# One block: gated mixing, linear recurrence, squared-ReLU MLP, final norm

A Trainium2 kernel in Tile, and a series of changes to it. Each change is traced through the code, then its result is given.

The kernel streams weights from HBM through the pool `wp`: `item` hands out one `[P, UB * P]` block at a time, already split into a rounded part `hi` and a remainder `lo`, so that fp32 products become several float32r matmuls. The mixing phase keeps its activations in `tp` and `xp` and walks `ORDER`, with epilogues on ScalarE, VectorE and GpSimd delayed by `later` and run by `tick`. The feed-forward phase, once those pools are closed, opens `mp`, `pd`, `pe` and `pu`, and runs the down projection as seven products per chunk, whose operand sums are formed in `dn_raw` and `a_`, mostly in place. Each product is added into the residual tiles `xk`, and `last` squares and normalises them once the last chunk reaches them. The scheduler records every read and write in code order and derives the semaphores and slot waits from that.

## The inputs

The reference program's inputs, by name, type and shape:

~~~text
x: float32 [1, 512, 1024]
norm_mix_g: float32 [1, 1024]
w_in: float32 [1, 1024, 6656]
conv_w: float32 [1, 4, 1280]
conv_b: float32 [1, 1280]
lru_w_a: float32 [1, 20, 64, 64]
lru_b_a: float32 [1, 20, 64]
lru_w_x: float32 [1, 20, 64, 64]
lru_b_x: float32 [1, 20, 64]
lru_lambda: float32 [1, 1280]
sgu_ln_g: float32 [1, 1024]
sgu_ln_b: float32 [1, 1024]
sgu_w_s: float32 [1, 8, 128, 128]
sgu_b_s: float32 [1, 8, 128]
w_branch_a: float32 [1, 1280, 1024]
w_branch_b: float32 [1, 1024, 1024]
w_out: float32 [1, 1024, 1024]
norm_ffn_g: float32 [1, 1024]
w_up: float32 [1, 1024, 4096]
w_down: float32 [1, 4096, 1024]
final_norm_g: float32 [1024]
~~~

## The kernel

This version passes the check below.

~~~python
from contextlib import ExitStack
import numpy as np
import concourse.bass as bass
import concourse.tile as tile
from concourse import mybir
from concourse.masks import make_identity
from concourse._compat import with_exitstack
F32 = mybir.dt.float32
F32R = mybir.dt.float32r
AF = mybir.ActivationFunctionType
ALU = mybir.AluOpType
P = 128
T = 512
D = 1024
KT = D // P
R = 1280
RT = R // P
NB = T // P
G = 8
FF = 4096
NCH = 4
FT = FF // NCH // P
EPS = 1e-6
UB = 8
WARM = 10
ORDER = (
    "gb0 x0 gb1 g0 gb2 x1 gb3 g1 gb4 x2 bb0 g2 bb1 x3 gb5 g3 bb2 x4 gb6 g4 bb3 x5 gb7 g5 bb4 x6 ga0 g6 "
    "bb5 x7 ga1 g7 bb6 x8 ga2 g8 bb7 x9 ga3 g9 ga4 ga5 ga6 ga7 ba0 ba1 ba2 ba3 ba4 ba5 ba6 ba7"
)
ORDER = [(s[:-1], int(s[-1])) for s in ORDER.split()]
C_GMIX = 0
C_GFFN = C_GMIX + KT
C_CW = C_GFFN + KT
C_CB = C_CW + 4 * RT
C_BA = C_CB + RT
C_BX = C_BA + RT
C_LAM = C_BX + RT
C_BS = C_LAM + RT
NPAR = C_BS + G
PRODUCTS = ("p1", "p2", "p5", "p6", "p3", "p7", "p4")
HK = KT // 2
HT = T // 2
AHEAD = 120
def mlp_steps():
    steps = [("up", 0, j) for j in range(FT)]
    for c in range(NCH):
        more = [("up", c + 1, j) for j in range(FT)] if c + 1 < NCH else []
        for q in PRODUCTS:
            steps.append(("dn", c, q))
            steps += more[:1]
            more = more[1:]
        steps += more
    return steps
@with_exitstack
def trunk(ctx: ExitStack, tc: tile.TileContext, xT, wall, wdn, lruw, wsT, par, ln, out):
    nc = tc.nc
    n_units = wall.shape[0]
    const = ctx.enter_context(tc.tile_pool(name="const", bufs=1))
    wp = ctx.enter_context(tc.tile_pool(name="wp", bufs=3))
    ps_stack = ExitStack()
    ps = ps_stack.enter_context(tc.tile_pool(name="ps", bufs=8, space=bass.MemoryType.PSUM, reuse_waits="tile"))
    x_stack, t_stack = ExitStack(), ExitStack()
    xp = x_stack.enter_context(tc.tile_pool(name="xp", bufs=24, side="right", reuse_waits="tile"))
    tp = t_stack.enter_context(tc.tile_pool(name="tp", bufs=54, reuse_waits="tile"))
    def t2(name, dt=F32, shape=None):
        return tp.tile(shape or [P, T], dt, tag="t2", name=name)
    def tx(name, dt=F32):
        return xp.tile([P, T], dt, tag="tx", name=name)
    def psum(name):
        return ps.tile([P, T], F32, tag="ps", name=name)
    par_sb = const.tile([P, NPAR], F32, name="par_sb")
    def pc(i):
        return par_sb[:, i : i + 1]
    ones = const.tile([P, P], F32, name="ones")
    nc.vector.memset(ones, 1.0 / D)
    warm = psum("warm")
    for _ in range(WARM):
        nc.tensor.matmul(warm[:, 0:P], ones, ones, start=True, stop=True)
    eps_t = const.tile([P, 1], F32, name="eps_t")
    nc.vector.memset(eps_t, EPS)
    first_table = const.tile([P, 1], F32, name="first_table")
    nc.scalar.activation(first_table, eps_t, AF.Sqrt)
    def split(src, hi, lo, scale=None):
        if scale is None:
            nc.scalar.activation(hi, src, AF.Copy)
            nc.vector.tensor_tensor(out=lo, in0=src, in1=hi.bitcast(F32), op=ALU.subtract)
        else:
            nc.scalar.activation(hi, src, AF.Copy, scale=scale)
            nc.vector.scalar_tensor_tensor(
                out=lo, in0=src, scalar=scale, in1=hi.bitcast(F32), op0=ALU.mult, op1=ALU.subtract
            )
    def parts(name, src, scale=None, shape=None, new=None):
        if new is None:
            hi, lo = t2(f"{name}h", F32R, shape), t2(f"{name}l", F32R, shape)
        else:
            hi, lo = new(f"{name}h", F32R), new(f"{name}l", F32R)
        split(src, hi, lo, scale)
        return hi, lo
    now = [0]
    due = {}
    mp = [None]
    def later(n, fn):
        due.setdefault(now[0] + n, []).append(fn)
    def tick():
        now[0] += 1
        for fn in due.pop(now[0], []):
            fn()
    n_first = n_units - NCH * FT
    items = [("u", u) for u in range(n_first)]
    steps = mlp_steps()
    for s in steps:
        if s[0] == "up":
            items.append(("u", n_first + s[1] * FT + s[2]))
        else:
            items += [("d", s[1], s[2], h) for h in range(2)]
    raws, ready, summed = {}, {}, set()
    dn_raw = {}
    pos = [0]
    def load_item(n, pieces=1):
        if n >= len(items) or items[n][0] != "u" or n in raws:
            return
        u = items[n][1]
        raws[n] = wp.tile([P, UB * P], F32, tag="wraw", name=f"wraw{u}")
        w = UB * P // pieces
        for i in range(pieces):
            nc.sync.dma_start(out=raws[n][:, i * w : (i + 1) * w], in_=wall[u][:, i * w : (i + 1) * w])
    def load_down(c, j):
        if c >= NCH:
            return
        q, h = ("b11", "b21", "b12", "b22")[j // 2], j % 2
        t = dn_raw[c, q, h] = mp[0].tile([P, 2 * T], F32, tag="raw", name=f"raw{c}{q}{h}", bufs=8)
        nc.sync.dma_start(out=t, in_=wdn[c, j])
    def sum_item(n):
        if n >= len(items) or items[n][0] != "d" or n in summed:
            return
        summed.add(n)
        _, c, q, h = items[n]
        terms = {
            "p5": ("b12", "b12", "b11"), "p6": ("b12", "b22", "b12"), "p7": ("b11", "b12", "b11"), "p4": ("b21", "b21", "b12")
        }.get(q)
        if terms:
            out_, in0, in1 = (dn_raw[c, x, h] for x in terms)
            nc.vector.tensor_tensor(out=out_, in0=in0, in1=in1, op=ALU.subtract)
    def split_item(n, pieces=1):
        if n >= len(items) or n in ready:
            return
        hi = wp.tile([P, UB * P], F32R, tag="whi", name=f"whi{n}")
        lo = wp.tile([P, UB * P], F32R, tag="wlo", name=f"wlo{n}")
        if items[n][0] == "u":
            src = raws.pop(n)
        else:
            _, c, q, h = items[n]
            sum_item(n)
            src = dn_raw[c, {"p1": "b11", "p2": "b21", "p5": "b12", "p6": "b12", "p3": "b22", "p7": "b11", "p4": "b21"}[q], h]
        w = UB * P // pieces
        for i in range(pieces):
            sl = slice(i * w, (i + 1) * w)
            split(src[:, sl], hi[:, sl], lo[:, sl])
        ready[n] = (hi, lo)
    def item():
        n = pos[0]
        pos[0] += 1
        ready.pop(n - 1, None)
        ahead = 3
        for i in range(ahead):
            split_item(n + i)
        for i in range(ahead, ahead + 2):
            sum_item(n + i)
        for i in range(ahead, 6):
            load_item(n + i)
        return ready[n]
    block = [UB, None]
    def blocks(n=1):
        if block[0] == UB:
            block[:] = [0, item()]
        sl = slice(block[0] * P, (block[0] + n) * P)
        block[0] += n
        return block[1][0][:, sl], block[1][1][:, sl]
    def mm3(acc, lhs, rhs, start, stop):
        nc.tensor.matmul(acc, lhs[0], rhs[0], start=start, stop=False)
        nc.tensor.matmul(acc, lhs[0], rhs[1], start=False, stop=False)
        nc.tensor.matmul(acc, lhs[1], rhs[0], start=False, stop=stop)
    def col_tile(name, mov):
        acc = psum(name)
        n = len(mov)
        for k in range(n):
            mm3(acc, blocks(), mov[k], k == 0, k == n - 1)
        return acc
    xts = [t2(f"xt{k}") for k in range(KT)]
    def load_x(k):
        nc.sync.dma_start(out=xts[k], in_=xT[k])
    nc.sync.dma_start(out=par_sb, in_=par)
    load_x(0)
    load_item(0, 2)
    load_x(1)
    load_x(2)
    load_item(1)
    load_x(3)
    load_x(4)
    load_item(2)
    for k in range(5, KT):
        load_x(k)
    xg = [None] * KT
    ssq = t2("ssq")
    def x_in(k):
        xg[k] = parts(f"xg{k}", xts[k], pc(C_GMIX + k), new=tx)
    def x_sq(k):
        if k == 0:
            nc.gpsimd.tensor_tensor(out=ssq, in0=xts[k], in1=xts[k], op=ALU.mult)
        else:
            sq = t2(f"sq{k}")
            nc.scalar.activation(sq, xts[k], AF.Square)
            nc.gpsimd.tensor_tensor(out=ssq, in0=ssq, in1=sq, op=ALU.add)
    with tc.manual_schedule():
        x_in(0)
        split_item(0, 2)
    r_tok = const.tile([P, NB], F32, name="r_tok")
    r_b = const.tile([P, T], F32, name="r_b")
    def rms_in():
        ms_t = psum("ms_t")
        for b in range(NB):
            nc.tensor.matmul(
                ms_t[:, 2 * b : 2 * b + 2], ssq[:, b * P : (b + 1) * P], ones[:, 0:2], start=True, stop=True
            )
        ms_b = psum("ms_b")
        nc.tensor.matmul(ms_b, ones, ssq, start=True, stop=True)
        nc.scalar.activation(
            r_tok, ms_t[:, 0 : 2 * NB].rearrange("p (b c) -> p b c", c=2)[:, :, 0], AF.Sqrt, bias=eps_t
        )
        nc.scalar.activation(r_b, ms_b, AF.Sqrt, bias=eps_t)
        nc.vector.reciprocal(r_tok, r_tok)
        nc.vector.reciprocal(r_b, r_b)
    def tok_half(name, h, mid=None):
        acc = [psum(f"{name}{h}_{b}") for b in range(NB)]
        for k in range(KT):
            if mid is not None:
                mid(k)
            w = blocks(4)
            for i, (wi, xi) in enumerate(((0, 0), (1, 0), (0, 1))):
                for b in range(NB):
                    nc.tensor.matmul(
                        acc[b], xg[k][xi][:, b * P : (b + 1) * P], w[wi],
                        start=k == 0 and i == 0, stop=k == KT - 1 and i == 2,
                    )
            if k % 2:
                tick()
        return acc
    def first(k):
        if k + 1 < KT:
            x_in(k + 1)
        if k < 6:
            x_sq(k)
        if k == 4:
            x_sq(6)
            x_sq(7)
        if k == KT - 1:
            rms_in()
    v_t = [[t2(f"v{b}_{h}") for h in range(2)] for b in range(NB)]
    u_t = [[tx(f"u{b}_{h}") for h in range(2)] for b in range(NB)]
    stats = const.tile([P, NB, 2, 6], F32, name="stats")
    mv = const.tile([P, NB, 2], F32, name="mv")
    rstd = const.tile([P, NB], F32, name="rstd")
    def v_out(h, acc):
        for b in range(NB):
            nc.scalar.activation(v_t[b][h], acc[b], AF.Gelu_apprx_tanh, scale=r_tok[:, b : b + 1])
            nc.vector.bn_stats(out=stats[:, b, h, :], in_=v_t[b][h])
    def v_stats():
        for b in range(NB):
            nc.vector.bn_aggr(out=mv[:, b, :], in_=stats[:, b, :, :].rearrange("p a c -> p (a c)"))
        nc.scalar.activation(rstd, mv[:, :, 1], AF.Sqrt, bias=eps_t)
        nc.vector.reciprocal(rstd, rstd)
    def u_out(h, acc):
        for b in range(NB):
            nc.scalar.activation(u_t[b][h], acc[b], AF.Gelu_apprx_tanh, scale=r_tok[:, b : b + 1])
    ln_sb = [[None, None], [None, None]]
    ws = []
    lw = []
    ident = const.tile([P, P], F32, name="ident")
    def side_loads():
        for i in range(2):
            for h in range(2):
                t = ln_sb[i][h] = t2(f"ln{i}_{h}")
                nc.scalar.dma_start(out=t, in_=ln[i : i + 1, h * T : (h + 1) * T].partition_broadcast(P))
        make_identity(nc, ident)
    def ws_in(i):
        raw = t2(f"wsr{i}")
        nc.scalar.dma_start(out=raw, in_=wsT[:, i * T : (i + 1) * T])
        nc.gpsimd.memset(raw.rearrange("p (g t) -> p g t", t=P)[64:128, :, 0:64], 0.0)
        later(1, lambda: ws.append(parts(f"ws{i}", raw)))
    def lw_in(i):
        raw = t2(f"lwr{i}")
        nc.scalar.dma_start(out=raw, in_=lruw[:, i * T : (i + 1) * T])
        later(1, lambda: lw.append(parts(f"lw{i}", raw)))
    def lru_block(j, n):
        s = (j % 2) * 2 + n
        return tuple(a[:, s * P : (s + 1) * P] for a in lw[j // 2])
    sp = const.tile([P, RT], F32, name="sp")
    ea = const.tile([P, RT], F32, name="ea")
    q = const.tile([P, RT], F32, name="q")
    q2 = const.tile([P, RT], F32, name="q2")
    cneg = const.tile([P, RT], F32, name="cneg")
    cpos = const.tile([P, RT], F32, name="cpos")
    def decay():
        lam = wp.tile([P, RT], F32, tag="wraw", name="lam")
        nc.sync.dma_start(out=lam, in_=par[:, C_LAM : C_LAM + RT])
        nc.scalar.activation(ea, lam, AF.Abs)
        nc.scalar.activation(ea, ea, AF.Exp, scale=-1.0)
        nc.vector.tensor_scalar(out=q, in0=ea, scalar1=2.0, scalar2=None, op0=ALU.add)
        nc.vector.reciprocal(q, q)
        nc.vector.tensor_tensor(out=q, in0=q, in1=ea, op=ALU.mult)
        nc.vector.tensor_tensor(out=q2, in0=q, in1=q, op=ALU.mult)
        nc.vector.memset(sp, 1.0 / 17.0)
        for n in range(15, 0, -2):
            nc.vector.tensor_tensor(out=sp, in0=sp, in1=q2, op=ALU.mult)
            nc.vector.tensor_scalar(out=sp, in0=sp, scalar1=1.0 / n, scalar2=None, op0=ALU.add)
        nc.vector.tensor_tensor(out=sp, in0=sp, in1=q, op=ALU.mult)
        nc.vector.tensor_scalar(out=q, in0=lam, scalar1=-1.0, scalar2=0.0, op0=ALU.mult, op1=ALU.max)
        nc.vector.scalar_tensor_tensor(out=sp, in0=sp, scalar=2.0, in1=q, op0=ALU.mult, op1=ALU.add)
        nc.vector.tensor_scalar(out=cneg, in0=sp, scalar1=-8.0, scalar2=None, op0=ALU.mult)
        nc.vector.tensor_scalar(out=cpos, in0=sp, scalar1=8.0, scalar2=None, op0=ALU.mult)
    vn = {}
    def norm_v(g):
        h, c0 = divmod(g * P, T)
        t = t2(f"vn{g}", F32, [P, NB, P])
        for b in range(NB):
            nc.vector.tensor_scalar(
                out=t[:, b, :], in0=v_t[b][h][:, c0 : c0 + P], scalar1=mv[:, b, 0:1], scalar2=rstd[:, b : b + 1],
                op0=ALU.subtract, op1=ALU.mult,
            )
        gl, bl = (ln_sb[i][h][:, c0 : c0 + P].unsqueeze(1).broadcast_to([P, NB, P]) for i in range(2))
        nc.vector.tensor_tensor(out=t, in0=t, in1=gl, op=ALU.mult)
        nc.vector.tensor_tensor(out=t, in0=t, in1=bl, op=ALU.add)
        vn[g] = parts(f"vn{g}", t, None, [P, NB, P])
    yb = [None] * G
    def mix(g):
        h, c0 = divmod(g * P, T)
        wg = tuple(a[:, (g % 4) * P : (g % 4 + 1) * P] for a in ws[g // 4])
        acc = psum(f"mix{g}")
        mm3(acc, wg, vn.pop(g), True, True)
        ybt = t2(f"ybt{g}", F32, [P, NB, P])
        for b in range(NB):
            nc.vector.scalar_tensor_tensor(
                out=ybt[:, b, :], in0=acc[:, b * P : (b + 1) * P], scalar=pc(C_BS + g),
                in1=u_t[b][h][:, c0 : c0 + P], op0=ALU.add, op1=ALU.mult,
            )
        def turn():
            tr = psum(f"ybT{g}")
            for b in range(NB):
                nc.tensor.transpose(tr[:, b * P : (b + 1) * P], ybt[:, b, :], ident)
            yb[g] = parts(f"yb{g}", tr)
        later(2, turn)
    acc = tok_half("v", 0, first)
    v_out(0, acc)
    later(1, side_loads)
    later(2, decay)
    later(3, lambda: ws_in(0))
    acc = tok_half("v", 1)
    v_out(1, acc)
    v_stats()
    for g in range(G):
        later(1 + g - g // 4, lambda g=g: norm_v(g))
    later(1, lambda: ws_in(1))
    later(5, lambda: lw_in(0))
    acc = tok_half("u", 0)
    u_out(0, acc)
    acc = tok_half("u", 1)
    u_out(1, acc)
    for g in range(G):
        later(1 + g, lambda g=g: mix(g))
    h_t, ya = [None] * RT, [None] * RT
    def x_out(j, acc):
        xrp = tp.tile([P, T + 4], F32, tag="xrp", name=f"xrp{j}", bufs=2)
        nc.gpsimd.memset(xrp[:, 0:4], 0.0)
        nc.vector.tensor_tensor(out=xrp[:, 4:], in0=acc, in1=r_b, op=ALU.mult)
        xr = t2(f"xr{j}")
        nc.vector.tensor_scalar(
            out=xr, in0=xrp[:, 1 : 1 + T], scalar1=pc(C_CW + j), scalar2=pc(C_CB + j), op0=ALU.mult, op1=ALU.add
        )
        for k in range(1, 4):
            nc.vector.scalar_tensor_tensor(
                out=xr, in0=xrp[:, 1 + k : 1 + k + T], scalar=pc(C_CW + k * RT + j), in1=xr, op0=ALU.mult, op1=ALU.add
            )
        ya_, yb_ = t2(f"xra{j}", F32R), t2(f"xrb{j}", F32R)
        lo_h, hi_h = slice(0, 64), slice(64, P)
        nc.scalar.activation(ya_[lo_h], xr[lo_h], AF.Copy)
        nc.scalar.activation(yb_[hi_h], xr[hi_h], AF.Copy)
        nc.vector.tensor_tensor(out=ya_[hi_h], in0=xr[lo_h], in1=ya_[lo_h].bitcast(F32), op=ALU.subtract)
        nc.vector.tensor_tensor(out=yb_[lo_h], in0=xr[hi_h], in1=yb_[hi_h].bitcast(F32), op=ALU.subtract)
        xs = (ya_, yb_)
        if j % 2 == 0 and j + 2 < RT:
            lw_in(j // 2 + 1)
        later(4, lambda: lru_gates(j, xr, xs))
    def lru_gates(j, xr, xs):
        acc = [psum(f"gate{j}_{n}") for n in range(2)]
        for n in range(2):
            w = lru_block(j, n)
            nc.tensor.matmul(acc[n], w[0], xs[n], start=True, stop=False)
            nc.tensor.matmul(acc[n], w[1], xs[n], start=False, stop=True)
        rg, ig = t2(f"rg{j}"), t2(f"ig{j}")
        lo_h, hi_h = slice(0, 64), slice(64, P)
        for dst, n, src, o, c in (
            (rg, 0, lo_h, lo_h, C_BA), (rg, 1, hi_h, hi_h, C_BA), (ig, 0, hi_h, lo_h, C_BX), (ig, 1, lo_h, hi_h, C_BX)
        ):
            nc.scalar.activation(dst[o], acc[n][src], AF.Sigmoid, bias=par_sb[o, c + j : c + j + 1])
        a, s, w = t2(f"a{j}"), t2(f"s{j}"), t2(f"w{j}")
        nc.scalar.activation(a, rg, AF.Exp, scale=cneg[:, j : j + 1])
        nc.scalar.activation(s, rg, AF.Tanh, scale=cpos[:, j : j + 1])
        nc.scalar.activation(w, a, AF.Square)
        nc.gpsimd.tensor_tensor(out=ig, in0=ig, in1=xr, op=ALU.mult)
        later(1, lambda: lru_norm(j, ig, a, s, w))
    def lru_norm(j, ig, a, s, w):
        nc.vector.scalar_tensor_tensor(out=w, in0=w, scalar=1.0, in1=s, op0=ALU.add, op1=ALU.mult)
        nc.scalar.activation(w, w, AF.Sqrt)
        later(1, lambda: lru_scan(j, ig, a, w))
    def lru_scan(j, ig, a, w):
        nc.vector.tensor_tensor(out=w, in0=w, in1=ig, op=ALU.mult)
        h_t[j] = t2(f"h{j}")
        nc.vector.tensor_tensor_scan(out=h_t[j], data0=a, data1=w, initial=0.0, op0=ALU.mult, op1=ALU.add)
    def g_out(j, acc):
        gr = t2(f"gr{j}")
        nc.vector.tensor_tensor(out=gr, in0=acc, in1=r_b, op=ALU.mult)
        nc.scalar.activation(gr, gr, AF.Gelu_apprx_tanh)
        def prod():
            nc.vector.tensor_tensor(out=gr, in0=gr, in1=h_t[j], op=ALU.mult)
            ya[j] = parts(f"ya{j}", gr)
        later(5, prod)
    sig = {}
    mg = [None] * KT
    def gate_out(kind, j, acc):
        gs = sig[kind, j] = t2(f"{kind}s{j}")
        nc.vector.tensor_tensor(out=gs, in0=acc, in1=r_b, op=ALU.mult)
        nc.scalar.activation(gs, gs, AF.Sigmoid)
    def branch_b_out(j, acc):
        gs = sig["gb", j]
        nc.vector.tensor_tensor(out=gs, in0=acc, in1=gs, op=ALU.mult)
    def branch_a_out(j, acc):
        gs = sig["ga", j]
        nc.vector.tensor_tensor(out=gs, in0=acc, in1=gs, op=ALU.mult)
        nc.vector.tensor_tensor(out=gs, in0=gs, in1=sig["gb", j], op=ALU.add)
        mg[j] = parts(f"mg{j}", gs)
    for kind, j in ORDER:
        acc = col_tile(f"{kind}{j}", {"bb": yb, "ba": ya}.get(kind, xg))
        if kind == "x":
            x_out(j, acc)
        elif kind == "g":
            g_out(j, acc)
        elif kind == "bb":
            branch_b_out(j, acc)
        elif kind == "ba":
            branch_a_out(j, acc)
        else:
            gate_out(kind, j, acc)
        tick()
    x_stack.close()
    x2p = ctx.enter_context(tc.tile_pool(name="x2p", bufs=24, side="right", reuse_waits="tile"))
    def t2x(name, dt=F32):
        return x2p.tile([P, T], dt, tag="t2x", name=name)
    x2, x2g = [], []
    ssq2 = t2("ssq2")
    for j in range(KT):
        xt = t2x(f"xres{j}")
        nc.scalar.dma_start(out=xt, in_=xT[j])
        acc = col_tile(f"o{j}", mg)
        nc.vector.tensor_tensor(out=xt, in0=acc, in1=xt, op=ALU.add)
        x2g.append(parts(f"x2{j}", xt, pc(C_GFFN + j), new=t2x))
        x2.append(xt)
        if j == 0:
            nc.scalar.activation(ssq2, xt, AF.Square)
        else:
            sq = t2(f"sqb{j}")
            nc.scalar.activation(sq, xt, AF.Square)
            nc.gpsimd.tensor_tensor(out=ssq2, in0=ssq2, in1=sq, op=ALU.add)
        tick()
    r2_b = const.tile([P, T], F32, name="r2_b")
    def rms_ffn():
        ms2 = pe.tile([P, T], F32, tag="e", name="ms2")
        nc.tensor.matmul(ms2, ones, ssq2, start=True, stop=True)
        nc.scalar.activation(r2_b, ms2, AF.Sqrt, bias=eps_t)
        nc.vector.reciprocal(r2_b, r2_b)
    later(1, rms_ffn)
    xk = [[None, None] for _ in range(NB)]
    def turn_x2(b, h):
        tr = pe.tile([P, T], F32, tag="e", name=f"x2T{b}_{h}")
        for i in range(HK):
            nc.tensor.transpose(tr[:, i * P : (i + 1) * P], x2[h * HK + i][:, b * P : (b + 1) * P], ident)
        xk[b][h] = mp[0].tile([P, T], F32, tag="xk", name=f"xk{b}_{h}", bufs=2 * NB)
        nc.scalar.activation(xk[b][h], tr, AF.Copy)
    made = [0] * NCH
    def up_out(c, j, name, acc):
        a = a_[c]
        made[c] += 1
        kh, kk = divmod(j, HK)
        if kk == 0:
            t = mp[0].tile([P, 2, HK, HT], F32, tag="fa", name=name, bufs=4)
            a[f"a1{kh + 1}"], a[f"a2{kh + 1}"] = t[:, 0], t[:, 1]
            a[kh] = t
        t = a[kh][:, :, kk, :]
        nc.vector.scalar_tensor_tensor(
            out=t, in0=acc.rearrange("p (a t) -> p a t", a=2), scalar=0.0,
            in1=r2_b.rearrange("p (a t) -> p a t", a=2), op0=ALU.max, op1=ALU.mult,
        )
        nc.scalar.activation(t, t, AF.Square)
    def up(c, j):
        acc = pu.tile([P, T], F32, tag="up", name=f"up{c}_{j}")
        for k in range(KT):
            mm3(acc, blocks(), x2g[k], k == 0, k == KT - 1)
        if c == 0:
            later(1, lambda: up_out(c, j, f"f{c}_{j}", acc))
            later(1, lambda: turn_x2(*divmod(j, 2)))
        else:
            up_out(c, j, f"f{c}_{j}", acc)
        load_down(*divmod(c * FT + j, FT))
        tick()
    def factor(c, q):
        a = a_[c]
        if q in ("p5", "p6"):
            a["s" + q[1]] = mp[0].tile([P, HK, HT], F32, tag="fs", name=f"s{c}{q}", bufs=2)
        for out_, in0, in1, op in {
            "p5": [("s5", "a21", "a22", ALU.add)],
            "p6": [("s6", "s5", "a11", ALU.subtract)],
            "p3": [("a12", "a12", "s6", ALU.subtract)],
            "p7": [("a11", "a11", "a21", ALU.subtract)],
        }.get(q, []):
            nc.vector.tensor_tensor(out=a[out_], in0=a[in0], in1=a[in1], op=op)
        src = a[{"p1": "a11", "p2": "a12", "p5": "s5", "p6": "s6", "p3": "a12", "p7": "a11", "p4": "a22"}[q]]
        hi, lo = (mp[0].tile([P, HK, HT], F32R, tag=f"f{x}", name=f"f{x}{c}{q}", bufs=2) for x in "hl")
        split(src, hi, lo)
        return hi, lo
    fac, bank = {}, {}
    def ahead_of(i):
        for s in steps[i + 1 :]:
            if s[0] == "dn":
                c, q = s[1:]
                if (c, q) not in fac and made[c] >= (HK if q == "p1" else FT):
                    fac[c, q] = factor(c, q)
                return
    def down(i, c, q, done):
        if (c, q) not in fac:
            fac[c, q] = factor(c, q)
        k = {"p1": "d", "p6": "d", "p7": "d", "p4": "d", "p2": "e", "p5": "e", "p3": "e"}[q]
        first = q in ("p1", "p2", "p5")
        if first:
            bank[k] = [(pd if k == "d" else pe).tile([P, T], F32, tag=k, name=f"{q}{c}_{j}") for j in range(2)]
        w = [item(), None]
        fh, fl = fac.pop((c, q))
        def mm(j, h):
            for kk in range(2 * h, 2 * h + 2):
                lhs = tuple(x[:, kk, j * P : (j + 1) * P] for x in (fh, fl))
                rhs = tuple(x[:, (kk - 2 * h) * T : (kk - 2 * h + 1) * T] for x in w[h])
                for n, (li, ri) in enumerate(((0, 0), (0, 1), (1, 0))):
                    nc.tensor.matmul(
                        bank[k][j], lhs[li], rhs[ri], start=first and kk == 0 and n == 0,
                        stop=kk == HK - 1 and n == 2, skip_group_check=True,
                    )
        mm(0, 0)
        mm(1, 0)
        w[1] = item()
        mm(0, 1)
        mm(1, 1)
        ahead_of(i)
        th, nh = {"p1": (0, 0), "p2": (0, 0), "p5": (1, 1), "p6": (0, 1), "p3": (0, 1), "p7": (1, 1), "p4": (1, 0)}[q]
        for j in range(2):
            x = xk[2 * th + j][nh]
            with tc.high_priority(offset=AHEAD):
                nc.vector.tensor_tensor(out=x, in0=bank[k][j], in1=x, op=ALU.add)
        done(q)
    gfin = [None]
    s3 = const.tile([P, NB, 2], F32, name="s3")
    r3 = const.tile([P, NB], F32, name="r3")
    def square(b, h):
        sq = mp[0].tile([P, T], F32, tag="fs", name=f"sqc{b}_{h}", bufs=2)
        nc.scalar.activation(sq, xk[b][h], AF.Square, accum_out=s3[:, b, h : h + 1])
    def finish(b):
        nc.vector.tensor_tensor(out=r3[:, b : b + 1], in0=s3[:, b, 0:1], in1=s3[:, b, 1:2], op=ALU.add)
        nc.scalar.activation(r3[:, b : b + 1], r3[:, b : b + 1], AF.Sqrt, bias=eps_t, scale=1.0 / D)
        nc.vector.reciprocal(r3[:, b : b + 1], r3[:, b : b + 1])
        for h in range(2):
            o = mp[0].tile([P, T], F32, tag="fa", name=f"o{b}_{h}", bufs=4)
            nc.vector.scalar_tensor_tensor(
                out=o, in0=xk[b][h], scalar=r3[:, b : b + 1], in1=gfin[0][:, h * T : (h + 1) * T],
                op0=ALU.mult, op1=ALU.mult,
            )
            (nc.sync, nc.scalar)[h].dma_start(out=out[b * P : (b + 1) * P, h * T : (h + 1) * T], in_=o)
    def last(q):
        for b, h in {"p2": [(0, 0), (1, 0)], "p3": [(0, 1), (1, 1)], "p7": [(2, 1), (3, 1)], "p4": [(2, 0), (3, 0)]}.get(q, []):
            square(b, h)
        for b in {"p3": (0, 1), "p4": (2, 3)}.get(q, ()):
            finish(b)
    t_stack.close()
    ps_stack.close()
    pd = ctx.enter_context(tc.tile_pool(name="pd", bufs=2, space=bass.MemoryType.PSUM, reuse_waits="tile"))
    pe = ctx.enter_context(tc.tile_pool(name="pe", bufs=4, space=bass.MemoryType.PSUM, reuse_waits="tile"))
    pu = ctx.enter_context(tc.tile_pool(name="pu", bufs=2, space=bass.MemoryType.PSUM, reuse_waits="tile"))
    mp[0] = ctx.enter_context(tc.tile_pool(name="mp", bufs=1, reuse_waits="tile"))
    gfin[0] = mp[0].tile([P, D], F32, tag="gfin", name="gfin")
    nc.scalar.dma_start(out=gfin[0], in_=ln[2:3, :].partition_broadcast(P))
    a_ = [{} for _ in range(NCH)]
    for i, step in enumerate(steps):
        if step[0] == "up":
            up(*step[1:])
            ahead_of(i)
        else:
            down(i, *step[1:], last if step[1] == NCH - 1 else lambda q: None)
    assert pos[0] == len(items) and block[0] == UB
def _blocks(w, cols):
    k = w.shape[0] // P
    return [w[i * P : (i + 1) * P, c : c + P] for c in cols for i in range(k)]
def _layout(i):
    w_in, w_a, w_b, w_o, w_up, w_dn = (
        np.asarray(i[n])[0] for n in ("w_in", "w_branch_a", "w_branch_b", "w_out", "w_up", "w_down")
    )
    o_g, o_u, o_v, o_ga, o_gb = R, 2 * R, 2 * R + D, 2 * R + 2 * D, 2 * R + 3 * D
    bl = []
    for o in (o_v, o_u):
        for h in range(2):
            for k in range(KT):
                bl += [w_in[k * P : (k + 1) * P, o + h * T + c * P : o + h * T + (c + 1) * P] for c in range(4)]
    srcs = {"x": (w_in, 0), "g": (w_in, o_g), "ga": (w_in, o_ga), "gb": (w_in, o_gb), "bb": (w_b, 0), "ba": (w_a, 0)}
    for kind, j in ORDER:
        w, o = srcs[kind]
        bl += _blocks(w, [o + j * P])
    bl += _blocks(w_o, range(0, D, P))
    bl += _blocks(w_up, range(0, FF, P))
    wall = np.stack(bl).reshape(-1, UB, P, P).transpose(0, 2, 1, 3).reshape(-1, P, UB * P)
    wdn = w_dn.reshape(NCH, 2, 2, 2, P, 2, T).transpose(0, 1, 5, 2, 4, 3, 6).reshape(NCH, 2, 2, 2, P, 2 * T)
    wdn = wdn.transpose(0, 2, 1, 3, 4, 5).reshape(NCH, 8, P, 2 * T)
    lruw = np.zeros((P, 2 * RT, P), np.float32)
    for n, name in enumerate(("lru_w_a", "lru_w_x")):
        w = np.asarray(i[name])[0]
        for j in range(RT):
            for s in (slice(0, 64), slice(64, P)):
                lruw[s, 2 * j, n * 64 : n * 64 + 64] = w[2 * j]
                lruw[s, 2 * j + 1, 64 - n * 64 : P - n * 64] = w[2 * j + 1]
    def cols(a):
        return np.asarray(a).reshape(-1, P).T
    par = np.concatenate(
        [
            cols(i["norm_mix_g"]), cols(i["norm_ffn_g"]), cols(i["conv_w"]),
            cols(i["conv_b"]), cols(i["lru_b_a"]), cols(i["lru_b_x"]), cols(i["lru_lambda"]), cols(i["sgu_b_s"]),
        ],
        axis=1,
    )
    return {
        "xT": np.asarray(i["x"])[0].T.reshape(KT, P, T),
        "wall": wall,
        "wdn": wdn,
        "lruw": lruw.reshape(P, -1),
        "wsT": np.asarray(i["sgu_w_s"])[0].transpose(2, 0, 1).reshape(P, -1),
        "par": par,
        "ln": np.concatenate([np.asarray(i["sgu_ln_g"]), np.asarray(i["sgu_ln_b"]), np.asarray(i["final_norm_g"])[None]], axis=0),
    }
def kernel(**inputs):
    import concourse.bacc as bacc
    from concourse.bass_utils import run_bass_kernel_spmd
    nc = bacc.Bacc("TRN2", target_bir_lowering=False, num_devices=1)
    arrays, args = {}, []
    for name, a in _layout(inputs).items():
        a = np.ascontiguousarray(a)
        arrays[f"in_{name}"] = a
        args.append(nc.dram_tensor(f"in_{name}", a.shape, mybir.dt.from_np(a.dtype), kind="ExternalInput").ap())
    args.append(nc.dram_tensor("out_y", (T, D), F32, kind="ExternalOutput").ap())
    with tile.TileContext(nc, schedule_with_timeline_sim=True) as tc:
        trunk(tc, *args)
    r = run_bass_kernel_spmd(nc, [arrays], core_ids=[0])
    return np.asarray(r.results[0]["out_y"])[None]
~~~

## The check

Each version is built for the chip and then run in the instruction-level simulator with its race detector on. The run must end, and the outputs must be finite and agree with the reference within bounds. A version can fail by a data race (a PSUM bank conflict among them), a semaphore race, a deadlock, NaN or inf, wrong values, a read of memory that it has not written, or a refusal by the build. The simulator fills memory that was never written with NaN and refuses most reads of bytes that still belong to an earlier tile. Tile gives a tile its slot at its first write; tiles of one tag take their slots in the order in which the code first writes them, while other ready work may be reordered; a deadlock over slots is found when the kernel is built.

## Change 1, to the kernel above

~~~diff
--- before.py
+++ after.py
@@ -144,8 +144,8 @@
     def split_item(n, pieces=1):
         if n >= len(items) or n in ready:
             return
-        hi = wp.tile([P, UB * P], F32R, tag="whi", name=f"whi{n}")
-        lo = wp.tile([P, UB * P], F32R, tag="wlo", name=f"wlo{n}")
+        hi = wp.tile([P, UB * P], F32R, tag="whi", name=f"whi{n}", bufs=4)
+        lo = wp.tile([P, UB * P], F32R, tag="wlo", name=f"wlo{n}", bufs=4)
         if items[n][0] == "u":
             src = raws.pop(n)
         else:
~~~

The change gives the `whi` and `wlo` tags of `wp` four slots each in place of three, and leaves the look-ahead in `item` as it is. Two things are to be checked: whether `wp` with its larger tags fits in SBUF beside `const`, the 54 slots of `tp` and the 24 of `xp`, and whether every `whi` and `wlo` tile keeps its slot until its last matmul has read it.

`wraw` keeps three slots of `[P, UB * P]` fp32, 4 KiB per partition each, 12 KiB in all. `whi` and `wlo` now have four such slots each, 16 KiB apiece, so `wp` takes 44 KiB. `const` holds `r_b` and `r2_b` at 2 KiB, `ones` and `ident` at 0.5 KiB and 968 bytes of small tiles, just under 6 KiB before padding. The 24 slots of `xp` take 48 KiB. `tp` asks for 54 slots of 2 KiB and two `xrp` tiles of `T + 4` floats, 112 KiB.

These pools are open together, and 6 + 44 + 48 + 112 is 210 KiB. The Trainium skill's page "SBUF — State Buffer" leaves 208 KiB per partition on trn2: 224 less 16 of DMA scratch. Some 110 KiB remain for `tp`, which needs 112.

The slots of `whi` and `wlo` are in order: `item` splits items n to n + 2 after the matmuls of item n − 1 are written, three live tiles against four. The build stops at `tp`, which has no room.

Verdict: the build refuses it.

Result: the version was refused by the build.

~~~text
ValueError: Not enough space for pool "tp" with 112.0625 kb per partition, max_allocated=0 in MemoryType.SB. There was 109.65625 kb per partition left
  Pool allocated at kernel.py:64
  line 663, in kernel: trunk(tc, *args)
~~~

## Change 2, to the kernel above

~~~diff
--- before.py
+++ after.py
@@ -140,7 +140,7 @@
         }.get(q)
         if terms:
             out_, in0, in1 = (dn_raw[c, x, h] for x in terms)
-            nc.vector.tensor_tensor(out=out_, in0=in0, in1=in1, op=ALU.subtract)
+            nc.gpsimd.tensor_tensor(out=out_, in0=in0, in1=in1, op=ALU.subtract)
     def split_item(n, pieces=1):
         if n >= len(items) or n in ready:
             return
@@ -161,13 +161,15 @@
         n = pos[0]
         pos[0] += 1
         ready.pop(n - 1, None)
-        ahead = 3
-        for i in range(ahead):
+        for i in range(3):
             split_item(n + i)
-        for i in range(ahead, ahead + 2):
-            sum_item(n + i)
-        for i in range(ahead, 6):
+        for i in range(3, 8):
+            if i < 5 or (n + i < len(items) and items[n + i][2:3] in (("p7",), ("p4",))):
+                sum_item(n + i)
+        for i in range(3, 6):
             load_item(n + i)
+        if items[n][0] == "u" and items[n][1] >= n_first:
+            load_down(*divmod(items[n][1] - n_first, FT))
         return ready[n]
     block = [UB, None]
     def blocks(n=1):
~~~

The change moves the subtractions of `sum_item` to GpSimd, issues those of `p7` and `p4` earlier, and adds a `load_down` call in `item` beside the one in `up`. Two things are to be checked: whether each in-place sum follows every read of the value it overwrites, and whether the eight `raw` slots serve all loads while each `dn_raw` entry names the tile its readers need.

The last chunk packs its items tightest: p1 at 0 and 1, p2 at 2, 3, p5 at 4, 5, p6 at 6, 7, p3 at 8, 9, p7 at 10, 11, p4 at 12, 13. p6's sum overwrites `b12`, which p5's split reads; `sum_item(6)` comes at item 2, offset 4, after `split_item(4)` in the same call. p7's sum reads that new `b12` and overwrites `b11` at item 3, offset 7, after p1's split and p5's sum. p4's sum overwrites `b21` at item 5; p2's split came at item 0. Second halves follow one item later. In earlier chunks `up` items widen the gaps. The scheduler turns this code order into waits between engines.

Each `up` calls `load_down(c, j)` in `item` and again after its matmuls, and the second call replaces `dn_raw[c, q, h]` before a sum or split is written. The first tile's only access is its own DMA, so its slot comes back when that lands. Load pair j therefore needs j + 1 slots, at most eight. The splits and sums that free a chunk's tiles need no later chunk's load, so no circle closes.

Verdict: it passes the check.

Result: the version passed the check.

## Change 3, to the kernel above

~~~diff
--- before.py
+++ after.py
@@ -59,9 +59,12 @@
     wp = ctx.enter_context(tc.tile_pool(name="wp", bufs=3))
     ps_stack = ExitStack()
     ps = ps_stack.enter_context(tc.tile_pool(name="ps", bufs=8, space=bass.MemoryType.PSUM, reuse_waits="tile"))
+    padp = ctx.enter_context(tc.tile_pool(name="padp", bufs=1, side="right"))
+    pad = padp.tile([P, 8], F32, name="pad")
+    nc.vector.memset(pad, 0.0)
     x_stack, t_stack = ExitStack(), ExitStack()
     xp = x_stack.enter_context(tc.tile_pool(name="xp", bufs=24, side="right", reuse_waits="tile"))
-    tp = t_stack.enter_context(tc.tile_pool(name="tp", bufs=54, reuse_waits="tile"))
+    tp = t_stack.enter_context(tc.tile_pool(name="tp", bufs=52, reuse_waits="tile"))
     def t2(name, dt=F32, shape=None):
         return tp.tile(shape or [P, T], dt, tag="t2", name=name)
     def tx(name, dt=F32):
@@ -141,6 +144,9 @@
         if terms:
             out_, in0, in1 = (dn_raw[c, x, h] for x in terms)
             nc.vector.tensor_tensor(out=out_, in0=in0, in1=in1, op=ALU.subtract)
+    def by_dma(n):
+        kind = items[n][0]
+        return n >= n_first and (kind == "u" or (items[n][1] == NCH - 1 and items[n][2] in ("p2", "p6", "p3", "p4")))
     def split_item(n, pieces=1):
         if n >= len(items) or n in ready:
             return
~~~

The change opens a right-side pool `padp` with one small zeroed tile before `xp`, cuts `tp` from 54 slots to 52, and defines `by_dma` without calling it. Two things are to be checked: whether the `t2` tiles can all be served from 52 slots without a circular wait, and whether `padp` keeps the right-side pools `xp` and `x2p` properly nested and within SBUF.

Take code order as a schedule and count `t2` tiles from first write to last read, with `ORDER` numbered from 1. Entering step 34 (`x8`) there are 16 `yb` parts, 8 `gb` gates, 2 `ga` gates, 2 parts of `lw4`, 14 `ya` parts, `gr7` and `ig`, `a`, `s`, `w` of index 7: 47. `xr8`, `xra8` and `xrb8` make 50; `lru_norm` then frees `s7`. Step 35 adds `ga2`, 50 again, and its scan ends at 48. Step 36 adds `gr8`, frees `h7` and writes two `ya7` parts: 50. `bb7` at step 37 is the last reader of the 16 `yb` parts. The other steps stay at 49 or below. With 52 slots the next tile in code order always finds one once the code before it has run, so no circle forms.

`padp` enters `ctx` before `xp` and lies beneath it on the right. `x_stack.close()` removes `xp`, `x2p` takes that place, and `ctx` closes `x2p` before `padp`. The sizes are 6 + 36 + 48 + 108 KiB and 32 bytes, 198 of 208 KiB; `mp` needs 108 KiB too.

Verdict: it passes the check.

Result: the version passed the check.

## Change 4, on top of change 3

~~~diff
--- before.py
+++ after.py
@@ -45,10 +45,15 @@
     steps = [("up", 0, j) for j in range(FT)]
     for c in range(NCH):
         more = [("up", c + 1, j) for j in range(FT)] if c + 1 < NCH else []
-        for q in PRODUCTS:
+        order = PRODUCTS if c + 1 < NCH else ("p2", "p1") + PRODUCTS[2:]
+        for q in order:
+            if c + 2 == NCH and q == "p4":
+                steps += more
+                more = []
             steps.append(("dn", c, q))
-            steps += more[:1]
-            more = more[1:]
+            n = 2 if c + 2 == NCH and q == "p3" else 1
+            steps += more[:n]
+            more = more[n:]
         steps += more
     return steps
 @with_exitstack
@@ -150,28 +155,34 @@
     def split_item(n, pieces=1):
         if n >= len(items) or n in ready:
             return
-        hi = wp.tile([P, UB * P], F32R, tag="whi", name=f"whi{n}")
-        lo = wp.tile([P, UB * P], F32R, tag="wlo", name=f"wlo{n}")
+        hi = wp.tile([P, UB * P], F32R, tag="whi", name=f"whi{n}", bufs=4)
+        lo = wp.tile([P, UB * P], F32R, tag="wlo", name=f"wlo{n}", bufs=4)
         if items[n][0] == "u":
             src = raws.pop(n)
         else:
             _, c, q, h = items[n]
             sum_item(n)
             src = dn_raw[c, {"p1": "b11", "p2": "b21", "p5": "b12", "p6": "b12", "p3": "b22", "p7": "b11", "p4": "b21"}[q], h]
-        w = UB * P // pieces
-        for i in range(pieces):
-            sl = slice(i * w, (i + 1) * w)
-            split(src[:, sl], hi[:, sl], lo[:, sl])
+        if by_dma(n):
+            nc.scalar.activation(hi, src, AF.Copy)
+            nc.scalar.activation(lo, hi.bitcast(F32), AF.Copy, scale=-1.0)
+            nc.gpsimd.dma_start(out=lo, in_=src, accum_op=ALU.add)
+        else:
+            w = UB * P // pieces
+            for i in range(pieces):
+                sl = slice(i * w, (i + 1) * w)
+                split(src[:, sl], hi[:, sl], lo[:, sl])
         ready[n] = (hi, lo)
     def item():
         n = pos[0]
         pos[0] += 1
         ready.pop(n - 1, None)
-        ahead = 3
+        ahead = 3 if n < n_first - 1 else 4
         for i in range(ahead):
             split_item(n + i)
-        for i in range(ahead, ahead + 2):
-            sum_item(n + i)
+        for i in range(ahead, 9):
+            if i < ahead + 2 or items[min(n + i, len(items) - 1)][2:3] == ("p5",):
+                sum_item(n + i)
         for i in range(ahead, 6):
             load_item(n + i)
         return ready[n]
~~~

The change reorders the steps of the last two chunks, forms some `lo` tiles by an accumulating DMA, deepens `whi` and `wlo` to four slots, and issues splits and `p5` sums earlier. Two things are to be checked: whether each accumulating DMA runs after the negated `hi` is in `lo` and before any matmul reads it, and whether each `square` in `last` reads `xk` after its final addition.

For an item chosen by `by_dma`, ACT writes `hi`, then writes `lo` as `hi` scaled by -1.0, and the GpSimd-issued DMA adds `src` into `lo`. Each names its tiles, so the scheduler places the DMA behind the ACT write, and the matmuls that read `lo` behind the DMA's completion. This place holds.

`down` adds a product into `xk[2 * th + j][nh]` and then calls `done(q)`. p1 and p2 both have `(0, 0)`, so both add into `xk[0][0]` and `xk[1][0]`. The last chunk now begins `("p2", "p1")`, while `last` still ties `[(0, 0), (1, 0)]` to `"p2"`. The order written is p2's additions, then `square(0, 0)` and `square(1, 0)`, then p1's additions. The derived waits keep it: p1's writes wait until the squares have read.

So `s3[:, 0, 0:1]` and `s3[:, 1, 0:1]` lack p1's contribution. After p3, `finish(0)` and `finish(1)` build `r3` from them and apply it to the complete `xk`. Tokens 0 to 255 are scaled by a wrong factor.

Verdict: it gives wrong values.

Result: the version gave wrong values.

~~~text
output 0 (1, 512, 1024): relative error 2.278e-02 (under 2e-2 is asked for); farthest at (0, 254, 103): 38.324371337890625 for 36.25181579589844
~~~

## Change 5, on top of change 3

~~~diff
--- before.py
+++ after.py
@@ -45,10 +45,15 @@
     steps = [("up", 0, j) for j in range(FT)]
     for c in range(NCH):
         more = [("up", c + 1, j) for j in range(FT)] if c + 1 < NCH else []
-        for q in PRODUCTS:
+        order = PRODUCTS if c + 1 < NCH else ("p2", "p1") + PRODUCTS[2:]
+        for q in order:
+            if c + 2 == NCH and q == "p4":
+                steps += more
+                more = []
             steps.append(("dn", c, q))
-            steps += more[:1]
-            more = more[1:]
+            n = 2 if c + 2 == NCH and q == "p3" else 1
+            steps += more[:n]
+            more = more[n:]
         steps += more
     return steps
 @with_exitstack
@@ -150,28 +155,40 @@
     def split_item(n, pieces=1):
         if n >= len(items) or n in ready:
             return
-        hi = wp.tile([P, UB * P], F32R, tag="whi", name=f"whi{n}")
-        lo = wp.tile([P, UB * P], F32R, tag="wlo", name=f"wlo{n}")
+        hi = wp.tile([P, UB * P], F32R, tag="whi", name=f"whi{n}", bufs=4)
+        lo = wp.tile([P, UB * P], F32R, tag="wlo", name=f"wlo{n}", bufs=4)
         if items[n][0] == "u":
             src = raws.pop(n)
         else:
             _, c, q, h = items[n]
             sum_item(n)
             src = dn_raw[c, {"p1": "b11", "p2": "b21", "p5": "b12", "p6": "b12", "p3": "b22", "p7": "b11", "p4": "b21"}[q], h]
-        w = UB * P // pieces
-        for i in range(pieces):
-            sl = slice(i * w, (i + 1) * w)
-            split(src[:, sl], hi[:, sl], lo[:, sl])
+        if by_dma(n):
+            nc.scalar.activation(hi, src, AF.Copy)
+            nc.scalar.activation(lo, hi.bitcast(F32), AF.Copy, scale=-1.0)
+            nc.gpsimd.dma_start(out=lo, in_=src, accum_op=ALU.add)
+        else:
+            w = UB * P // pieces
+            for i in range(pieces):
+                sl = slice(i * w, (i + 1) * w)
+                split(src[:, sl], hi[:, sl], lo[:, sl])
         ready[n] = (hi, lo)
+    prep = [None]
+    def ahead_of(n, whole):
+        if prep[0] is not None:
+            prep[0](n, whole)
     def item():
         n = pos[0]
         pos[0] += 1
         ready.pop(n - 1, None)
-        ahead = 3
-        for i in range(ahead):
-            split_item(n + i)
-        for i in range(ahead, ahead + 2):
-            sum_item(n + i)
+        ahead = 3 if n < n_first - 1 else 4
+        for i in range(7):
+            if i < ahead:
+                ahead_of(n + i, True)
+                split_item(n + i)
+            else:
+                ahead_of(n + i, False)
+                sum_item(n + i)
         for i in range(ahead, 6):
             load_item(n + i)
         return ready[n]
@@ -517,7 +534,11 @@
             up_out(c, j, f"f{c}_{j}", acc)
         load_down(*divmod(c * FT + j, FT))
         tick()
-    def factor(c, q):
+    fsum, fac, bank = set(), {}, {}
+    def factor_sum(c, q):
+        if (c, q) in fsum:
+            return
+        fsum.add((c, q))
         a = a_[c]
         if q in ("p5", "p6"):
             a["s" + q[1]] = mp[0].tile([P, HK, HT], F32, tag="fs", name=f"s{c}{q}", bufs=2)
@@ -528,27 +549,26 @@
             "p7": [("a11", "a11", "a21", ALU.subtract)],
         }.get(q, []):
             nc.vector.tensor_tensor(out=a[out_], in0=a[in0], in1=a[in1], op=op)
-        src = a[{"p1": "a11", "p2": "a12", "p5": "s5", "p6": "s6", "p3": "a12", "p7": "a11", "p4": "a22"}[q]]
+    def factor(c, q):
+        if (c, q) in fac:
+            return
+        factor_sum(c, q)
+        src = a_[c][{"p1": "a11", "p2": "a12", "p5": "s5", "p6": "s6", "p3": "a12", "p7": "a11", "p4": "a22"}[q]]
         hi, lo = (mp[0].tile([P, HK, HT], F32R, tag=f"f{x}", name=f"f{x}{c}{q}", bufs=2) for x in "hl")
         split(src, hi, lo)
-        return hi, lo
-    fac, bank = {}, {}
-    def ahead_of(i):
-        for s in steps[i + 1 :]:
-            if s[0] == "dn":
-                c, q = s[1:]
-                if (c, q) not in fac and made[c] >= (HK if q == "p1" else FT):
-                    fac[c, q] = factor(c, q)
-                return
-    def down(i, c, q, done):
-        if (c, q) not in fac:
-            fac[c, q] = factor(c, q)
+        fac[c, q] = (hi, lo)
+    def hidden(n, whole):
+        if n < len(items) and items[n][0] == "d" and items[n][3] == 0:
+            c, q = items[n][1:3]
+            if made[c] >= (HK if q == "p1" else FT):
+                (factor if whole else factor_sum)(c, q)
+    def down(c, q, done):
         k = {"p1": "d", "p6": "d", "p7": "d", "p4": "d", "p2": "e", "p5": "e", "p3": "e"}[q]
         first = q in ("p1", "p2", "p5")
         if first:
             bank[k] = [(pd if k == "d" else pe).tile([P, T], F32, tag=k, name=f"{q}{c}_{j}") for j in range(2)]
         w = [item(), None]
-        fh, fl = fac.pop((c, q))
+        fh, fl = fac[c, q]
         def mm(j, h):
             for kk in range(2 * h, 2 * h + 2):
                 lhs = tuple(x[:, kk, j * P : (j + 1) * P] for x in (fh, fl))
@@ -563,7 +583,6 @@
         w[1] = item()
         mm(0, 1)
         mm(1, 1)
-        ahead_of(i)
         th, nh = {"p1": (0, 0), "p2": (0, 0), "p5": (1, 1), "p6": (0, 1), "p3": (0, 1), "p7": (1, 1), "p4": (1, 0)}[q]
         for j in range(2):
             x = xk[2 * th + j][nh]
@@ -588,7 +607,7 @@
             )
             (nc.sync, nc.scalar)[h].dma_start(out=out[b * P : (b + 1) * P, h * T : (h + 1) * T], in_=o)
     def last(q):
-        for b, h in {"p2": [(0, 0), (1, 0)], "p3": [(0, 1), (1, 1)], "p7": [(2, 1), (3, 1)], "p4": [(2, 0), (3, 0)]}.get(q, []):
+        for b, h in {"p1": [(0, 0), (1, 0)], "p3": [(0, 1), (1, 1)], "p7": [(2, 1), (3, 1)], "p4": [(2, 0), (3, 0)]}.get(q, []):
             square(b, h)
         for b in {"p3": (0, 1), "p4": (2, 3)}.get(q, ()):
             finish(b)
@@ -601,12 +620,12 @@
     gfin[0] = mp[0].tile([P, D], F32, tag="gfin", name="gfin")
     nc.scalar.dma_start(out=gfin[0], in_=ln[2:3, :].partition_broadcast(P))
     a_ = [{} for _ in range(NCH)]
-    for i, step in enumerate(steps):
+    prep[0] = hidden
+    for step in steps:
         if step[0] == "up":
             up(*step[1:])
-            ahead_of(i)
-        else:
-            down(i, *step[1:], last if step[1] == NCH - 1 else lambda q: None)
+        else:
+            down(*step[1:], last if step[1] == NCH - 1 else lambda q: None)
     assert pos[0] == len(items) and block[0] == UB
 def _blocks(w, cols):
     k = w.shape[0] // P
~~~

The change reorders the last chunks, forms some `lo` tiles by accumulating DMA, and prepares factors from `item`, whole up to three items ahead and sums up to six. Two things are to be checked: whether the two slots each of `fh`, `fl` and `fs` can serve the tiles in the order written, and whether each in-place sum in `factor_sum` follows the splits that need the old value.

Number the last chunk's items p2 0, 1, p1 2, 3, p5 4, 5, p6 6, 7, p3 8, 9, p7 10, 11, p4 12, 13. At item 1, offset 3, p5's factor is a third `fh` tile against two slots; it waits for p2's matmuls, whose operands are already written, so no circle closes. `s5` and `s6` have had all readers written when `square` asks for `fs`. The sums in `factor_sum` hold too: p3's overwrites `a12` at item 2, after p2's split, and p7's overwrites `a11` at item 4, after p1's split and p6's sum.

The same loop, `for i in range(7)`, also drives the weights: `split_item` to offset 3, `sum_item` to offset 6. At item 0 it writes `sum_item(6)`, p6's `b12 = b22 - b12`. p5's split reads `b12` in `split_item(4)`, offset 3, at item 1. The second halves do the same: `sum_item(7)` at item 1, `split_item(5)` at item 2.

p5 therefore multiplies by `b22 - (b12 - b11)` in place of `b12 - b11`. That product enters `xk[2][1]` and `xk[3][1]`, and through bank `e` with p3 also `xk[0][1]` and `xk[1][1]`: wrong values.

Verdict: it gives wrong values.

Result: the version gave wrong values.

~~~text
output 0 (1, 512, 1024): relative error 8.174e-01 (under 2e-2 is asked for); farthest at (0, 365, 608): -34.27052307128906 for 13.4562349319458
~~~

## Change 6, to the kernel above

~~~diff
--- before.py
+++ after.py
@@ -141,27 +141,35 @@
         if terms:
             out_, in0, in1 = (dn_raw[c, x, h] for x in terms)
             nc.vector.tensor_tensor(out=out_, in0=in0, in1=in1, op=ALU.subtract)
+    def by_dma(n):
+        kind = items[n][0]
+        return n >= n_first and (kind == "u" or (items[n][1] == NCH - 1 and items[n][2] in ("p2", "p6", "p3", "p4")))
     def split_item(n, pieces=1):
         if n >= len(items) or n in ready:
             return
-        hi = wp.tile([P, UB * P], F32R, tag="whi", name=f"whi{n}")
-        lo = wp.tile([P, UB * P], F32R, tag="wlo", name=f"wlo{n}")
+        hi = wp.tile([P, UB * P], F32R, tag="whi", name=f"whi{n}", bufs=4)
+        lo = wp.tile([P, UB * P], F32R, tag="wlo", name=f"wlo{n}", bufs=4)
         if items[n][0] == "u":
             src = raws.pop(n)
         else:
             _, c, q, h = items[n]
             sum_item(n)
             src = dn_raw[c, {"p1": "b11", "p2": "b21", "p5": "b12", "p6": "b12", "p3": "b22", "p7": "b11", "p4": "b21"}[q], h]
-        w = UB * P // pieces
-        for i in range(pieces):
-            sl = slice(i * w, (i + 1) * w)
-            split(src[:, sl], hi[:, sl], lo[:, sl])
+        if by_dma(n):
+            nc.scalar.activation(hi, src, AF.Copy)
+            nc.scalar.activation(lo, hi.bitcast(F32), AF.Copy, scale=-1.0)
+            nc.gpsimd.dma_start(out=lo, in_=src, accum_op=ALU.add)
+        else:
+            w = UB * P // pieces
+            for i in range(pieces):
+                sl = slice(i * w, (i + 1) * w)
+                split(src[:, sl], hi[:, sl], lo[:, sl])
         ready[n] = (hi, lo)
     def item():
         n = pos[0]
         pos[0] += 1
         ready.pop(n - 1, None)
-        ahead = 3
+        ahead = 3 if n < n_first - 1 else 4
         for i in range(ahead):
             split_item(n + i)
         for i in range(ahead, ahead + 2):
~~~

The change forms the `lo` tiles chosen by `by_dma` with an accumulating DMA, gives `whi` and `wlo` four slots, and splits four items ahead from item `n_first - 1` on. Two things are to be checked: whether each accumulating DMA is ordered between the write of the negated `hi` and the matmuls that read `lo`, and whether the larger `wp` fits in SBUF beside `const`, `tp` and `xp`.

In the `by_dma` branch ACT writes `hi`, then `lo` as a negated copy of `hi`, and `nc.gpsimd.dma_start(out=lo, in_=src, accum_op=ALU.add)` reads and rewrites `lo`. The matmuls read `lo` through `ready[n]`, later in the code. Each access names the tile, so the scheduler makes the DMA wait for ACT and the matmuls wait for the DMA's completion. The first place holds.

For the second, add up the pools open while `tp` is. `wp` has three `wraw` slots and four each of `whi` and `wlo`, eleven of 4 KiB: 44 KiB. `const`, with `r_b` and `r2_b` at 2 KiB each, `ones`, `ident` and small tiles, comes to 6 KiB. `xp` has 24 slots of 2 KiB, 48 KiB. That is 98 KiB of the 208 KiB per partition usable on trn2, which leaves 110.

`tp` still has `bufs=54`: 54 × 2 KiB is 108 KiB, and two `xrp` tiles of 516 floats add 4 KiB. The 112 KiB do not fit in 110, so the build refuses the pool `tp`.

Verdict: the build refuses it.

Result: the version was refused by the build.

~~~text
ValueError: Not enough space for pool "tp" with 112.0625 kb per partition, max_allocated=0 in MemoryType.SB. There was 109.65625 kb per partition left
  Pool allocated at kernel.py:64
  line 671, in kernel: trunk(tc, *args)
~~~

## Change 7, on top of change 3

~~~diff
--- before.py
+++ after.py
@@ -59,9 +59,6 @@
     wp = ctx.enter_context(tc.tile_pool(name="wp", bufs=3))
     ps_stack = ExitStack()
     ps = ps_stack.enter_context(tc.tile_pool(name="ps", bufs=8, space=bass.MemoryType.PSUM, reuse_waits="tile"))
-    padp = ctx.enter_context(tc.tile_pool(name="padp", bufs=1, side="right"))
-    pad = padp.tile([P, 8], F32, name="pad")
-    nc.vector.memset(pad, 0.0)
     x_stack, t_stack = ExitStack(), ExitStack()
     xp = x_stack.enter_context(tc.tile_pool(name="xp", bufs=24, side="right", reuse_waits="tile"))
     tp = t_stack.enter_context(tc.tile_pool(name="tp", bufs=52, reuse_waits="tile"))
@@ -150,8 +147,8 @@
     def split_item(n, pieces=1):
         if n >= len(items) or n in ready:
             return
-        hi = wp.tile([P, UB * P], F32R, tag="whi", name=f"whi{n}")
-        lo = wp.tile([P, UB * P], F32R, tag="wlo", name=f"wlo{n}")
+        hi = wp.tile([P, UB * P], F32R, tag="whi", name=f"whi{n}", bufs=4)
+        lo = wp.tile([P, UB * P], F32R, tag="wlo", name=f"wlo{n}", bufs=4)
         if items[n][0] == "u":
             src = raws.pop(n)
         else:
@@ -167,7 +164,7 @@
         n = pos[0]
         pos[0] += 1
         ready.pop(n - 1, None)
-        ahead = 3
+        ahead = 3 if n < n_first - 1 else 4
         for i in range(ahead):
             split_item(n + i)
         for i in range(ahead, ahead + 2):
~~~

The change removes `padp`, gives `whi` and `wlo` four slots each, and splits four items ahead from item `n_first - 1` on. Two things are to be checked: whether the larger `wp` fits in SBUF beside `const`, the 52 slots of `tp` and the 24 of `xp`, and whether each `raws` or `dn_raw` source exists, with its sums in order, when `split_item` reaches it one item earlier.

`wp` now has three `wraw` slots and four each of `whi` and `wlo`, eleven of 4 KiB: 44 KiB. `const` takes 6 KiB, `xp` 48, and `tp` 52 × 2 KiB plus two `xrp` tiles, 108 KiB. Their sum is 206 KiB, within the 208 that the Trainium skill's page "SBUF — State Buffer" leaves usable. Later `x2p` takes 48 and `mp` 108 in the same places.

From item `n_first - 1` on, `item` splits offsets 0 to 3 and loads offsets 4 and 5. A `u` item is loaded at offset 5, two calls before its split; item `n_first + 2`, first split at the switch, was loaded by call `n_first - 3`. Two waiting raws fit three `wraw` slots. The first half of `b11` of chunk 0 arrives with `up(0, 0)` and is split during `up(0, 5)`.

With the last chunk counted from p1 at 0, p5 is at 4 and p6 at 6. At item 1 `split_item(4)` precedes `sum_item(6)`, the split loop being first. p7's sum at item 5 follows p6's at item 1, and p4's at item 7 follows p2's split.

Verdict: it passes the check.

Result: the version passed the check.

## Change 8, on top of change 7

~~~diff
--- before.py
+++ after.py
@@ -155,10 +155,15 @@
             _, c, q, h = items[n]
             sum_item(n)
             src = dn_raw[c, {"p1": "b11", "p2": "b21", "p5": "b12", "p6": "b12", "p3": "b22", "p7": "b11", "p4": "b21"}[q], h]
-        w = UB * P // pieces
-        for i in range(pieces):
-            sl = slice(i * w, (i + 1) * w)
-            split(src[:, sl], hi[:, sl], lo[:, sl])
+        if by_dma(n):
+            nc.scalar.activation(hi, src, AF.Copy)
+            nc.scalar.activation(lo, hi.bitcast(F32), AF.Copy, scale=-1.0)
+            nc.gpsimd.dma_start(out=lo, in_=src, accum_op=ALU.add)
+        else:
+            w = UB * P // pieces
+            for i in range(pieces):
+                sl = slice(i * w, (i + 1) * w)
+                split(src[:, sl], hi[:, sl], lo[:, sl])
         ready[n] = (hi, lo)
     def item():
         n = pos[0]
~~~

The change forms the `lo` tiles chosen by `by_dma` as a negated copy of `hi`, to which a GpSimd-issued DMA adds `src`. Two things are to be checked: whether each such DMA starts after the negated copy is written and ends before a matmul reads `lo`, and whether `src`, in `wraw` or `dn_raw`, stays unchanged until that DMA has read it.

For a chosen item ACT writes `hi`, then `lo` as `hi` scaled by -1.0, and a GpSimd-issued DMA adds `src`. The Trainium skill's page "DMA: Bandwidth & Descriptors" ties accumulation to GpSimd's queue and says that nothing holds the destination bytes between the DMA's read and its write, so completion semaphores must order the accesses. The scheduler records the DMA as an accessor of `lo`: it issues after ACT's write, and the matmuls that take `lo` from `ready[n]` wait for its full count. The result is `src - hi`, the same remainder as `split` forms.

For a `u` item `src` is a `wraw` tile. The DMA is one of its accessors, so the slot is released only after the DMA has read it, and the next load into that slot waits. In the last chunk, counted from p1 at 0, p2's `b21` is split at items −1 and 0, and p4's sum overwrites it at items 7 and 8, behind that read. The sums feeding p6's `b12` and p4's `b21` are written before their splits; p3 reads `b22` as loaded.

Verdict: it passes the check.

Result: the version passed the check.

## Change 9, to the kernel above

~~~diff
--- before.py
+++ after.py
@@ -45,10 +45,15 @@
     steps = [("up", 0, j) for j in range(FT)]
     for c in range(NCH):
         more = [("up", c + 1, j) for j in range(FT)] if c + 1 < NCH else []
-        for q in PRODUCTS:
+        order = PRODUCTS if c + 1 < NCH else ("p2", "p1") + PRODUCTS[2:]
+        for q in order:
+            if c + 2 == NCH and q == "p4":
+                steps += more
+                more = []
             steps.append(("dn", c, q))
-            steps += more[:1]
-            more = more[1:]
+            n = 2 if c + 2 == NCH and q == "p3" else 1
+            steps += more[:n]
+            more = more[n:]
         steps += more
     return steps
 @with_exitstack
@@ -141,6 +146,9 @@
         if terms:
             out_, in0, in1 = (dn_raw[c, x, h] for x in terms)
             nc.vector.tensor_tensor(out=out_, in0=in0, in1=in1, op=ALU.subtract)
+    def by_dma(n):
+        kind = items[n][0]
+        return n >= n_first and (kind == "u" or (items[n][1] == NCH - 1 and items[n][2] in ("p2", "p6", "p3", "p4")))
     def split_item(n, pieces=1):
         if n >= len(items) or n in ready:
             return
@@ -152,10 +160,15 @@
             _, c, q, h = items[n]
             sum_item(n)
             src = dn_raw[c, {"p1": "b11", "p2": "b21", "p5": "b12", "p6": "b12", "p3": "b22", "p7": "b11", "p4": "b21"}[q], h]
-        w = UB * P // pieces
-        for i in range(pieces):
-            sl = slice(i * w, (i + 1) * w)
-            split(src[:, sl], hi[:, sl], lo[:, sl])
+        if by_dma(n):
+            nc.scalar.activation(hi, src, AF.Copy)
+            nc.scalar.activation(lo, hi.bitcast(F32), AF.Copy, scale=-1.0)
+            nc.gpsimd.dma_start(out=lo, in_=src, accum_op=ALU.add)
+        else:
+            w = UB * P // pieces
+            for i in range(pieces):
+                sl = slice(i * w, (i + 1) * w)
+                split(src[:, sl], hi[:, sl], lo[:, sl])
         ready[n] = (hi, lo)
     def item():
         n = pos[0]
~~~

The change puts `p2` before `p1` in the last chunk, regroups the `up` steps before it, and forms the `lo` tiles chosen by `by_dma` with an accumulating DMA. Two things are to be checked: whether every `square` called by `last` reads its `xk` tile after the last product has been added to it, and whether each accumulating DMA completes on `lo` before a matmul reads it.

In `down`, p1 and p2 share `(th, nh)` = `(0, 0)`: each adds its bank into `xk[0][0]` and `xk[1][0]` and then calls `done(q)`. For the last chunk `order` is now `("p2", "p1") + PRODUCTS[2:]`, and `done` is `last`, whose table gives `"p2": [(0, 0), (1, 0)]`. The accesses of `xk[0][0]` are therefore written in this order: p2's addition, the `Square` read by `square(0, 0)`, p1's addition. The scheduler keeps it, since p1's in-place write must wait for the earlier read. `xk[1][0]` goes the same way.

`accum_out=s3[:, b, h : h + 1]` thus stores, for blocks 0 and 1 and the first 512 columns, a sum of squares without the last chunk's p1. `finish(0)` and `finish(1)`, called after p3, take `r3` from these sums and multiply it into `xk` values that do contain p1. The rows of tokens 0 to 255 carry a wrong scale.

The accumulating DMA is in order: it reads and writes `lo` after ACT's negated copy, and the matmuls naming `lo` wait for its completion. The values are wrong through the squares alone.

Verdict: it gives wrong values.

Result: the version gave wrong values.

~~~text
output 0 (1, 512, 1024): relative error 2.278e-02 (under 2e-2 is asked for); farthest at (0, 254, 103): 38.324371337890625 for 36.25184631347656
~~~
